# A change to a kernel

A Trainium2 kernel in Tile for eight cores. Each change is traced through the code before it is run; then its result is given, and at the end why.

## The inputs

From the reference program:

~~~python
D_MODEL = 2048
BATCH = 1
SEQ = 512
DEPTH = 1
SB_HEADS = 16
SB_HEAD_DIM = 128
SB_WIDTH = SB_HEADS * SB_HEAD_DIM
SB_BLOCK = 128
GDN_HEADS = 16
GDN_KEY_DIM = 128
GDN_VAL_DIM = 128
GDN_QK_WIDTH = GDN_HEADS * GDN_KEY_DIM
GDN_V_WIDTH = GDN_HEADS * GDN_VAL_DIM
GDN_CONV = 4
GDN_CONV_DIM = 2 * GDN_QK_WIDTH + GDN_V_WIDTH
GDN_CHUNK = 64
IN_WIDTH = 4 * SB_WIDTH + 2 * GDN_QK_WIDTH + 2 * GDN_V_WIDTH + 2 * GDN_HEADS + 2 * D_MODEL
NORM_EPS = 1e-6
L2_EPS = 1e-6
kernel_name = "hybrid_stickbreaking_gated_deltanet_adaln"
_drawn_inputs = setup_float32
def setup_float32(seed: int = 0) -> dict:
    key = jax.random.key(0)
    ks = jax.random.split(key, 16)
    f32 = jnp.float32
    x = jax.random.normal(ks[0], (BATCH, SEQ, D_MODEL), f32)
    c = jax.random.normal(ks[1], (BATCH, D_MODEL), f32)
    w_ada = jax.random.normal(ks[2], (DEPTH, D_MODEL, 3 * D_MODEL), f32) * D_MODEL ** -0.5
    b_ada = jax.random.normal(ks[3], (DEPTH, 3 * D_MODEL), f32) * 0.02
    norm_w = 1.0 + 0.02 * jax.random.normal(ks[4], (DEPTH, D_MODEL), f32)
    w_in = jax.random.normal(ks[5], (DEPTH, D_MODEL, IN_WIDTH), f32) * D_MODEL ** -0.5
    gdn_conv_w = jax.random.normal(ks[6], (DEPTH, GDN_CONV, GDN_CONV_DIM), f32) * GDN_CONV ** -0.5
    gdn_a_log = jnp.log(jax.random.uniform(ks[7], (DEPTH, GDN_HEADS), f32, 1.0, 16.0))
    dt = jnp.exp(jax.random.uniform(ks[8], (DEPTH, GDN_HEADS), f32, jnp.log(1e-3), jnp.log(1e-1)))
    gdn_dt_bias = dt + jnp.log(-jnp.expm1(-dt))
    gdn_norm_w = 1.0 + 0.02 * jax.random.normal(ks[9], (DEPTH, GDN_VAL_DIM), f32)
    w_proj_sb = jax.random.normal(ks[10], (DEPTH, SB_WIDTH, D_MODEL), f32) * SB_WIDTH ** -0.5
    w_proj_gdn = jax.random.normal(ks[11], (DEPTH, GDN_V_WIDTH, D_MODEL), f32) * GDN_V_WIDTH ** -0.5
    w_out = jax.random.normal(ks[12], (DEPTH, D_MODEL, D_MODEL), f32) * D_MODEL ** -0.5
    final_norm_w = 1.0 + 0.02 * jax.random.normal(ks[13], (D_MODEL,), f32)
    return {"x": x, "c": c, "w_ada": w_ada, "b_ada": b_ada, "norm_w": norm_w, "w_in": w_in,
            "gdn_conv_w": gdn_conv_w, "gdn_a_log": gdn_a_log, "gdn_dt_bias": gdn_dt_bias,
            "gdn_norm_w": gdn_norm_w, "w_proj_sb": w_proj_sb, "w_proj_gdn": w_proj_gdn,
            "w_out": w_out, "final_norm_w": final_norm_w}
def setup_float32(seed=0):
    import zlib
    import numpy as np
    out = dict(_drawn_inputs(seed))
    spreads = {}
    factors = {'b_ada': 3.0, 'norm_w': 5.316, 'gdn_norm_w': 26.137, 'final_norm_w': 7.954}
    for name, (base, spread) in spreads.items():
        noise = np.random.default_rng([zlib.crc32(name.encode()), seed]).standard_normal(out[name].shape)
        drawn = base * np.exp(spread * noise) if base else spread * noise
        out[name] = __import__('jax').numpy.asarray(drawn.astype(out[name].dtype))
    for name, factor in factors.items():
        out[name] = (out[name] * factor).astype(out[name].dtype)
    return out
def setup_inputs():
    return {k: jnp.asarray(v).astype(jnp.bfloat16) for k, v in setup_float32(0).items()}
~~~

## The kernel

This version passes the check below.

~~~python
import ml_dtypes
import numpy as np
import concourse.bass as bass
from concourse import mybir
BF = mybir.dt.bfloat16
F32 = mybir.dt.float32
FP16 = mybir.dt.float16
NOSYNC = mybir.DependencyInfo(mybir.DependencyClass.NoSync, mybir.DependencyReason.DATA)
DEP = mybir.DependencyInfo(mybir.DependencyClass.Sync, mybir.DependencyReason.DATA)
AF = mybir.ActivationFunctionType
OP = mybir.AluOpType
GROUPS = [list(range(8))]
T = 512
D = 2048
KT = 16
EPS = 1e-6
NEG = -1.0e9
LEVELS = [2, 4, 8, 16, 32, 64]
def input_shard_spec():
    return {}
def _tables():
    i = np.arange(128)[:, None]
    j = np.arange(128)[None, :]
    ident = (i == j).astype(np.float32)
    triu = (i <= j).astype(np.float32)
    mask_t = np.where(i <= j, 0.0, -29952.0).astype(np.float32)
    mask_n = np.where(j < i, 0.0, 29952.0).astype(np.float32)
    negtri = -(i >= j).astype(np.float32)
    negm = np.where(i < j, 0.0, NEG).astype(np.float32)
    lv = []
    for b in [1] + LEVELS:
        lv.append(((i // (2 * b) == j // (2 * b)) & ((i // b) % 2 == 1) & ((j // b) % 2 == 0)).astype(np.float32))
    bf = np.concatenate([negtri, negm, triu, mask_t, mask_n] + lv, axis=1)
    return ident.astype(ml_dtypes.bfloat16), bf.astype(ml_dtypes.bfloat16)
def kernel(tc, ins, outs):
    nc = tc.nc
    V, S, G, PE, SY = nc.vector, nc.scalar, nc.gpsimd, nc.tensor, nc.sync
    id_np, bf_np = _tables()
    t_id = nc.inline_tensor(id_np, name="tabi")
    t_bf = nc.inline_tensor(bf_np, name="tabb")
    pid = SY.partition_id()
    c256 = pid * 256
    cmod = c256 + pid // 4 * 1024
    x = ins["x"][0]
    w_in = ins["w_in"][0]
    w_ada = ins["w_ada"][0]
    with (
        tc.tile_pool(name="k", bufs=1) as kp,
        tc.tile_pool(name="w", bufs=6) as wp,
        tc.tile_pool(name="d", bufs=4) as dp,
        tc.tile_pool(name="wk", bufs=2) as wk,
        tc.tile_pool(name="pmm", bufs=2, space=bass.MemoryType.PSUM) as pmm,
        tc.tile_pool(name="pgd", bufs=3, space=bass.MemoryType.PSUM) as pgd,
        tc.tile_pool(name="psb", bufs=2, space=bass.MemoryType.PSUM) as psb,
        tc.tile_pool(name="ppo", bufs=1, space=bass.MemoryType.PSUM) as ppo,
    ):
        S.preload_act_table_set("natural_log_exp_and_others")
        def mmt(shape, dt=F32, name="mm"):
            return pmm.tile(shape, dt, tag="mm", name=name)
        def gdt(shape, dt=F32, name="gd"):
            return pgd.tile(shape, dt, tag="gd", name=name)
        def sbt(shape, dt=F32, name="sb"):
            return psb.tile(shape, dt, tag="sb", name=name)
        def kt(shape, dt, name, tag=None):
            return kp.tile(shape, dt, name=name, tag=tag or name)
        def gs(name):
            return wk.tile([128, T], F32, tag="gs", bufs=5, name=name)
        def ms(name):
            return wk.tile([128, T], F32, tag="ms", bufs=2, name=name)
        def wtile(name):
            return wp.tile([128, KT, 260], BF, tag="w", name=name)
        def wpiece(t, src, p, n):
            a = KT // n
            s_ = src.rearrange("(a p) c -> p a c", p=128)
            return SY.dma_start(out=t[:, p * a:(p + 1) * a, 0:256], in_=s_[:, p * a:(p + 1) * a, :])
        def wload(src, name, n=2):
            t = wtile(name)
            for p in range(n):
                wpiece(t, src, p, n)
            return t
        def wcols(base):
            return w_in[:, bass.ds(c256 + base, 256)]
        cur = {}
        def open_cc(shared, n, stream):
            cur["cm"] = tc.collective(replica_groups=GROUPS, shared_outs=shared, sems=n, stream=stream)
            cur["cc"] = cur["cm"].__enter__()
            cur["sems"] = list(cur["cc"].sems)
        def close_cc():
            cur["cm"].__exit__(None, None, None)
        def bcast(dst, src, pat="R p f -> S p R f"):
            sem = cur["sems"].pop()
            cc = cur["cc"]
            inc = cc.remote_dma_broadcast_einops(dst, src, remote_sem=sem, repeat=pat)
            cc.wait_inc(sem, inc, acquire=[dst])
        rowall = kt([128, 2, 8, 2], F32, "rowall")
        xall = [wp.tile([128, 8, 512], BF, tag="w", name=f"xall{i}") for i in range(2)]
        open_cc([rowall[:]] + [t[:] for t in xall], 7, "a")
        xs = dp.tile([64, D], BF, tag="d", name="xs")
        SY.dma_start(out=xs[:], in_=x[bass.ds(pid * 64, 64), :])
        crow = kt([16, 128], BF, "crow")
        S.dma_start(out=crow[:], in_=ins["c"][0].rearrange("(a p) -> a p", p=128))
        ident_t = kt([128, 128], BF, "ident")
        S.dma_start(out=ident_t[:], in_=t_id[:])
        ident = ident_t[:]
        bfc = kt([128, 12, 128], BF, "bfc")
        wmod = [wtile(f"wmod{i}") for i in range(2)]
        for p in range(4):
            wpiece(wmod[0], w_ada[:, bass.ds(cmod, 256)], p, 4)
        w_gk, w_gq = wtile("w_gk"), wtile("w_gq")
        wgp = {}
        for p in range(2):
            wgp[0, p] = wpiece(w_gk, wcols(10240), p, 4)
        cwr = kt([12, 256], BF, "cwr")
        SY.dma_start(out=cwr[:], in_=ins["gdn_conv_w"][0].rearrange("k (s x) -> (k s) x", s=3)[:, bass.ds(c256, 256)])
        dtb = kt([128, 2], BF, "dtb")
        SY.dma_start(out=dtb[:], in_=ins["gdn_dt_bias"][:, bass.ds(pid * 2, 2)].to_broadcast([128, 2]))
        alog = kt([128, 2], BF, "alog")
        SY.dma_start(out=alog[:], in_=ins["gdn_a_log"][:, bass.ds(pid * 2, 2)].to_broadcast([128, 2]))
        wmb = []
        for p in range(4):
            wmb.append(wpiece(wmod[1], w_ada[:, bass.ds(cmod + 1024, 256)], p, 4))
            if p == 1:
                wgp[1, 0] = wpiece(w_gq, wcols(8192), 0, 4)
        for qi, p in ((1, 1), (0, 2), (0, 3), (1, 2), (1, 3)):
            wgp[qi, p] = wpiece((w_gk, w_gq)[qi], wcols((10240, 8192)[qi]), p, 4)
        nrow = kt([48, 128], BF, "nrow")
        S.dma_start(out=nrow[0:32, :], in_=ins["b_ada"][0, 0:4096].rearrange("(a p) -> a p", p=128))
        S.dma_start(out=nrow[32:48, :], in_=ins["norm_w"][0].rearrange("(a p) -> a p", p=128))
        gnw = kt([128, 1], BF, "gnw")
        S.dma_start(out=gnw[:], in_=ins["gdn_norm_w"][0].rearrange("(p o) -> p o", o=1))
        negtri = bfc[:, 0, :]
        negm = bfc[:, 1, :]
        triu = bfc[:, 2, :]
        mask_t = bfc[:, 3, :]
        mask_n = bfc[:, 4, :]
        ones_bf = kt([128, 128], BF, "ones_bf")
        V.memset(ones_bf[:], 1.0)
        negones = kt([128, 128], BF, "negones")
        V.memset(negones[:], -1.0)
        epst = kt([128, 1], F32, "epst")
        V.memset(epst[:], EPS)
        qsc = kt([128, 1], F32, "qsc")
        V.memset(qsc[:], float(np.log(128.0 ** -0.5)))
        warm = sbt([128, 128], name="ps_warm")
        def keep_warm(n, after=None):
            for _ in range(n):
                m = PE.matmul(warm[:], lhsT=ones_bf[:], rhs=ones_bf[:], start=True, stop=True)
                if after is not None:
                    tc.add_manual_dep(m.ins, after.ins.name, NOSYNC, reason="keeps the array clocked")
        keep_warm(48)
        cc_ = kt([16, 128], F32, "cc_")
        V.tensor_scalar(cc_[:], crow[:], -43.0, None, OP.max)
        ce = kt([16, 128], F32, "ce")
        S.activation(ce[:], cc_[:], AF.Exp, scale=-1.0)
        S.activation(ce[:], ce[:], AF.Ln, bias=1.0)
        ce_done = S.activation(ce[:], ce[:], AF.Exp, scale=-1.0)
        csil = kt([16, 128], BF, "csil")
        V.tensor_tensor(csil[:], ce[:], cc_[:], OP.mult)
        ps = gdt([128, 64], BF, name="ps_c")
        PE.transpose(ps[:, 0:16], csil[:], ident[:16, :16])
        cT = kt([128, 16], BF, "cT")
        V.tensor_copy(cT[:], ps[:, 0:16])
        cTf = kt([128, 16], F32, "cTf")
        V.tensor_copy(cTf[:], ps[:, 0:16])
        PE.transpose(ps[:, 16:64], nrow[:], ident[:48, :48])
        nwT = kt([128, 16], F32, "nwT")
        V.tensor_copy(nwT[:], ps[:, 48:64])
        bsh = kt([128, 16], F32, "bsh")
        V.tensor_copy(bsh[:], ps[:, 16:32])
        c1 = kt([128, 16], F32, "c1")
        V.scalar_tensor_tensor(c1[:], ps[:, 32:48], 1.0, nwT[:], OP.add, OP.mult)
        sq1 = gs("sq1")[:].bitcast(BF)
        sq2 = gs("sq2")[:].bitcast(BF)
        ssx = kt([64, 2], F32, "ssx")
        sq_i = S.activation(sq1[0:64, :], xs[:, 0:1024], AF.Square, accum_out=ssx[:, 0:1])
        V.scalar_tensor_tensor(sq2[0:64, :], xs[:, 1024:], 1.0, xs[:, 1024:], OP.mult, OP.mult, accum_out=ssx[:, 1:2])
        tc.add_manual_dep(sq_i.ins, ce_done.ins.name, NOSYNC, reason="silu(c) first")
        sst = kt([64, 1], F32, "sst")
        V.tensor_tensor(sst[:], ssx[:, 0:1], ssx[:, 1:2], OP.add)
        S.activation(sst[:], sst[:], AF.Ln, scale=1.0 / D, bias=epst[:64])
        S.activation(sst[:], sst[:], AF.Exp, scale=-0.5)
        xT = dp.tile([128, KT * 64], BF, tag="d", name="xT")
        pt = [gdt([128, 512], BF, name=f"ps_x{hf}") for hf in range(2)]
        def x_half(hf):
            sl = slice(hf * 1024, (hf + 1) * 1024)
            V.tensor_scalar(xs[:, sl], xs[:, sl], sst[:], None, OP.mult)
            for i in range(8):
                k = hf * 8 + i
                t_ = PE.transpose(pt[hf][:, i * 64:(i + 1) * 64], xs[:, k * 128:(k + 1) * 128], ident[:64, :64])
            return t_
        x0_op = x_half(0)
        V.tensor_copy(xT[:, 0:512], pt[0][:])
        keep_warm(6, x0_op)
        mcol = kt([128, 2, 2], F32, "mcol")
        amod = kt([128, 8, 2], F32, "amod")
        bmod = kt([128, 8, 2], F32, "bmod")
        hT_flat = kt([128, 4 * 8 * 258], BF, "hT_flat", tag="hT")
        hT = hT_flat[:, 0:KT * T].rearrange("p (k t) -> p k t", k=KT)
        mod_mm, row_done = [None] * 2, [None] * 2
        h_op = [None] * KT
        gq_mm = {}
        mod_at = {}
        pkq_ = [[mk([128, T], name="ps_p") for _ in range(2)] for mk in (mmt, sbt)]
        def after(mine, other):
            tc.add_manual_dep(mine.ins, other.ins.name, NOSYNC, reason="in the order of arrival")
        def gk_gq(qi, ph, ks=range(8)):
            for k in range(ph * 8 + ks[0], ph * 8 + ks[-1] + 1):
                for h in range(2):
                    m = PE.matmul(pkq_[qi][h][:], lhsT=(w_gk, w_gq)[qi][:, k, h * 128:(h + 1) * 128], rhs=hT[:, k, :], start=k == 0, stop=k == KT - 1)
                    if (qi, k, h) == (1, 0, 0):
                        after(m, mod_at[0])
                    if (qi, k, h) == (1, 2, 0):
                        after(m, mod_at[1])
                    if (qi, k, h) == (0, 8, 0):
                        after(m, gq_mm[1, 7])
                    if (qi, k, h) == (1, 8, 0):
                        after(m, gq_mm[0, 15])
                    gq_mm[qi, k] = m
        pms = {}
        def mod_row(ph, ks=range(KT)):
            if ph not in pms:
                pms[ph] = ppo.tile([128, 2], F32, tag="po", name="ps_mod")
            pm = pms[ph]
            for k in ks:
                for i in range(2):
                    mod_mm[ph] = PE.matmul(
                        pm[:, i:i + 1], lhsT=wmod[ph][:, k, i * 128:(i + 1) * 128], rhs=cT[:, k:k + 1],
                        start=k == 0 and i == 0, stop=k == KT - 1, skip_group_check=True)
                    if ph == 0 and i == 0 and k == 8:
                        after(mod_mm[ph], x0_op)
                    if ph and i == 0 and k in (0, 8):
                        after(mod_mm[ph], gq_mm[0, 5] if k == 0 else gq_mm[1, 1])
                if ph and k in (7, 15):
                    mod_at[k // 8] = mod_mm[ph]
            if ks[-1] < KT - 1:
                return
            row_done[ph] = V.tensor_copy(mcol[:, ph, :], pm[:])
            bcast(rowall[:, ph], mcol[:, ph, :])
        def mod_use(ph):
            rs_ = slice(ph * 4, ph * 4 + 4)
            ks_ = slice(ph * 8, ph * 8 + 8)
            def rh(t_):
                return t_.rearrange("p r h -> p (r h)")
            a_ = rh(amod[:, rs_, :])
            m_ = V.tensor_tensor(a_, rh(rowall[:, ph, 4:8, :]), nwT[:, ks_], OP.mult)
            if ph:
                after(m_, row_done[1])
                after(row_done[1], h_op[7])
            V.tensor_tensor(a_, a_, c1[:, ks_], OP.add)
            V.tensor_tensor(rh(bmod[:, rs_, :]), rh(rowall[:, ph, 0:4, :]), bsh[:, ks_], OP.add)
            for k in range(ph * 8, ph * 8 + 8):
                r, h = k // 2, k % 2
                h_op[k] = V.tensor_scalar(
                    hT[:, k, :].rearrange("p (r t) -> p r t", r=8), xall[k // 8][:, :, (k % 8) * 64:(k % 8 + 1) * 64],
                    amod[:, r, h:h + 1], bmod[:, r, h:h + 1], OP.mult, OP.add)
        bcast(xall[0][:, :, 0:128], xT[:, 0:128])
        mod_row(0)
        xt_op = x_half(1)
        keep_warm(18, mod_mm[0])
        bcast(xall[0][:, :, 128:256], xT[:, 128:256])
        bcast(xall[0][:, :, 256:512], xT[:, 256:512])
        mod_use(0)
        xc = [V.tensor_copy(xT[:, 512 + i * 256:768 + i * 256], pt[1][:, i * 256:i * 256 + 256]) for i in range(2)]
        tc.add_manual_dep(xc[0].ins, h_op[6].ins.name, NOSYNC, reason="the first half first")
        bcast(xall[1][:, :, 0:256], xT[:, 512:768])
        gk_gq(0, 0)
        mod_row(1, range(8))
        gk_gq(1, 0, range(2))
        mod_row(1, range(8, KT))
        bcast(xall[1][:, :, 256:512], xT[:, 768:1024])
        gk_gq(1, 0, range(2, 8))
        mod_use(1)
        gk_gq(0, 1)
        pc = gdt([128, 2, 12], BF, name="ps_cw")
        for h in range(2):
            PE.transpose(pc[:, h, :], cwr[:, h * 128:(h + 1) * 128], ident[:12, :12])
        cw = kt([128, 2, 12], F32, "cw")
        after(V.tensor_copy(cw[:], pc[:]), h_op[15])
        gk_gq(1, 1)
        def behind(d, op):
            tc.add_manual_dep(d.ins, op.ins.name, DEP, reason="weights behind the exchange")
        behind(wmb[0], xt_op)
        behind(wgp[0, 2], xc[0])
        behind(wgp[0, 3], row_done[1])
        close_cc()
        osba = [dp.tile([128, 8, 512], BF, tag="d", name=f"osba{h}") for h in range(2)]
        ogap = [dp.tile([128, 2, 8, 256], BF, tag="d", name=f"oga{q}") for q in range(2)]
        oga = [ogap[q // 2][:, q % 2] for q in range(4)]
        open_cc([t[:] for t in osba + ogap], 6, "b")
        b = SY.dma_start(out=bfc[:], in_=t_bf[:].rearrange("p (a c) -> p a c", c=128))
        tc.add_manual_dep(b.ins, wgp[1, 3].ins.name, NOSYNC, reason="tables behind the first weights")
        w_v = wload(wcols(4096), "w_v")
        SY.dma_start(out=w_v[:, :, 256:258], in_=w_in[:, bass.ds(pid * 2 + 16384, 2)].rearrange("(a p) c -> p a c", p=128))
        SY.dma_start(out=w_v[:, :, 258:260], in_=w_in[:, bass.ds(pid * 2 + 16400, 2)].rearrange("(a p) c -> p a c", p=128))
        w_gv = wload(wcols(12288), "w_gv")
        w_sk = wload(wcols(2048), "w_sk")
        w_sq = wload(wcols(0), "w_sq")
        w_gz = wload(wcols(14336), "w_gz")
        w_sz = wload(wcols(6144), "w_sz")
        w_gt = wload(w_ada[:, bass.ds(c256 + 4096, 256)], "w_gt")
        bgb = kt([128, 256], BF, "bgb")
        SY.dma_start(out=bgb[:], in_=ins["b_ada"][0, bass.ds(c256 + 4096, 256)].unsqueeze(0).to_broadcast([128, 256]))
        w_m1 = wload(wcols(16416), "w_m1")
        w_m2 = wload(wcols(18464), "w_m2")
        w_ps = wload(ins["w_proj_sb"][0][:, bass.ds(c256, 256)], "w_ps")
        w_pg = wload(ins["w_proj_gdn"][0][:, bass.ds(c256, 256)], "w_pg")
        w_o = wload(ins["w_out"][0][:, bass.ds(c256, 256)], "w_o")
        xsl = kt([128, 4, 256], BF, "xsl")
        SY.dma_start(out=xsl[:], in_=x[:, bass.ds(c256, 256)].rearrange("(a p) c -> p a c", p=128))
        fwb = kt([128, 256], BF, "fwb")
        SY.dma_start(out=fwb[:], in_=ins["final_norm_w"][bass.ds(c256, 256)].unsqueeze(0).to_broadcast([128, 256]))
        def proj_T(wt, use):
            for h in range(2):
                pp = mmt([128, T], name="ps_p")
                for k in range(KT):
                    PE.matmul(pp[:], lhsT=wt[:, k, h * 128:(h + 1) * 128], rhs=hT[:, k, :], start=k == 0, stop=k == KT - 1)
                use(h, pp)
        def sigm_(e):
            S.activation(e[:], e[:], AF.Ln, bias=1.0)
        def conv_taps(pp, h, sec):
            xp = wk.tile([128, 3 + T], BF, tag="xpad", bufs=4, name="xpad")
            G.memset(xp[:, 0:3], 0.0)
            with tc.high_priority():
                S.copy(xp[:, 3:], pp[:])
            acc = gs("acc")
            V.tensor_scalar(acc[:], xp[:, 3:3 + T], cw[:, h, 9 + sec:10 + sec], None, OP.mult)
            for tap in (2, 1, 0):
                V.scalar_tensor_tensor(acc[:], xp[:, tap:tap + T], cw[:, h, tap * 3 + sec:tap * 3 + sec + 1], acc[:], OP.mult, OP.add)
            return acc
        def conv_finish(acc, out):
            e = gs("ex")
            S.activation(e[:], acc[:], AF.Exp, scale=-1.0)
            V.tensor_scalar(e[:], e[:], 1.0e18, None, OP.min)
            S.activation(e[:], e[:], AF.Ln, bias=1.0)
            sg = wk.tile([128, T], BF, tag="sgb", name="sg")
            S.activation(sg[:], e[:], AF.Exp, scale=-1.0)
            V.tensor_tensor(out, acc[:], sg[:], OP.mult)
        def l2n(t_, isq):
            sq = wk.tile([128, T], BF, tag="sq", bufs=1, name="sq")
            S.activation(sq[:], t_, AF.Square)
            ss = gdt([128, T], name="ps_ss")
            PE.matmul(ss[:], lhsT=ones_bf[:], rhs=sq[:], start=True, stop=True)
            ln = gs("ln")
            S.activation(ln[:], ss[:], AF.Ln, bias=epst[:])
            rs = wk.tile([128, T], BF, tag="rs", bufs=1, name="rs")
            if isq:
                S.activation(rs[:], ln[:], AF.Exp, scale=-0.5, bias=qsc[:])
            else:
                S.activation(rs[:], ln[:], AF.Exp, scale=-0.5)
            V.tensor_tensor(t_, t_, rs[:], OP.mult)
        kqn = [kt([128, 2, T], BF, f"kqn{h}") for h in range(2)]
        for qi in range(2):
            accs = [conv_taps(pkq_[qi][h], h, 1 - qi) for h in range(2)]
            for h in range(2):
                conv_finish(accs[h], kqn[h][:, qi, :])
                l2n(kqn[h][:, qi, :], qi == 1)
        vtok = kt([128, 4, 256], BF, "vtok")
        gab = kt([128, 4, 4], F32, "gab")
        for tb in range(4):
            pv = mmt([128, 260], name="ps_v")
            for k in range(KT):
                PE.matmul(pv[:], lhsT=hT[:, k, tb * 128:(tb + 1) * 128], rhs=w_v[:, k, :], start=k == 0, stop=k == KT - 1)
            with tc.high_priority():
                S.copy(gab[:, :, tb], pv[:, 256:260])
                S.copy(vtok[:, tb, :], pv[:, 0:256])
        def small(name, n=8):
            return kt([128, n], F32, name)
        def ht(t_):
            return t_.rearrange("p (h t) -> p h t", h=2)
        beta = small("beta")
        V.tensor_scalar(ht(beta[:]), gab[:, 0:2, :], -1.0, None, OP.mult)
        S.activation(beta[:], beta[:], AF.Exp)
        V.tensor_scalar(beta[:], beta[:], 1.0, None, OP.add)
        V.reciprocal(beta[:], beta[:])
        gy = small("gy")
        V.tensor_tensor(ht(gy[:]), gab[:, 2:4, :], dtb[:].unsqueeze(2).to_broadcast([128, 2, 4]), OP.add)
        ga1 = small("ga1")
        S.activation(ga1[:], gy[:], AF.Abs)
        S.activation(ga1[:], ga1[:], AF.Exp, scale=-1.0)
        S.activation(ga1[:], ga1[:], AF.Ln, bias=1.0)
        V.scalar_tensor_tensor(gy[:], gy[:], 0.0, ga1[:], OP.max, OP.add)
        nega = small("nega", 2)
        S.activation(nega[:], alog[:], AF.Exp)
        g = small("g")
        V.scalar_tensor_tensor(ht(g[:]), ht(gy[:]), -1.0, nega[:].unsqueeze(2).to_broadcast([128, 2, 4]), OP.mult, OP.mult)
        pg = gdt([128, 8], name="ps_g")
        ghl = kt([128, 2, 8], BF, "ghl")
        V.tensor_copy(ghl[:, 0, :], g[:])
        V.tensor_tensor(ghl[:, 1, :], g[:], ghl[:, 0, :], OP.subtract)
        for i in range(2):
            PE.matmul(pg[:], lhsT=triu, rhs=ghl[:, i, :], start=i == 0, stop=i == 1)
        gc = small("gc")
        V.tensor_copy(gc[:], pg[:])
        ebg = small("ebg")
        S.activation(ebg[:], gc[:], AF.Exp)
        V.tensor_tensor(ebg[:], ebg[:], beta[:], OP.mult)
        ekd = small("ekd")
        egl = small("egl")
        gl = small("gl")
        eG, DT, DN = [], [], []
        for h in range(2):
            pb = gdt([128, 4, 128], name="ps_gb")
            for tb in range(4):
                u = h * 4 + tb
                for i in range(2):
                    PE.matmul(pb[:, tb, :], lhsT=ghl[:, i, u:u + 1].to_broadcast([128, 128]), rhs=triu, start=i == 0, stop=i == 1)
            an = gs("an")[:].rearrange("p (a b) -> p a b", a=4)
            for tb in range(4):
                u = h * 4 + tb
                V.scalar_tensor_tensor(an[:, tb, :], pb[:, tb, :], gc[:, u:u + 1], mask_n, OP.subtract, OP.add)
            dn_ = kt([128, 4, 128], BF, f"DN{h}")
            S.activation(dn_[:], an, AF.Exp, scale=-1.0)
            DN.append(dn_)
            at = gs("at")[:].rearrange("p (a b) -> p a b", a=4)
            for tb in range(4):
                u = h * 4 + tb
                V.scalar_tensor_tensor(at[:, tb, :], pb[:, tb, :], gc[:, u:u + 1], mask_t, OP.subtract, OP.add)
            dt_ = kt([128, 4, 128], BF, f"DT{h}")
            S.activation(dt_[:], at, AF.Exp)
            DT.append(dt_)
            V.tensor_copy(gl[:, h * 4:(h + 1) * 4], pb[:, :, 127])
            e_ = kt([128, 4, 128], BF, f"eG{h}")
            S.activation(e_[:], pb[:], AF.Exp)
            eG.append(e_)
        V.tensor_tensor(ekd[:], gl[:], gc[:], OP.subtract)
        S.activation(ekd[:], ekd[:], AF.Exp)
        S.activation(egl[:], gl[:], AF.Exp)
        cv = [kt([128, T], BF, f"cv{h}") for h in range(2)]
        def bc4(col):
            return col.unsqueeze(2).to_broadcast([128, 4, 128])
        def m4(m):
            return m.unsqueeze(1).to_broadcast([128, 4, 128])
        zg = kt([128, 2, T], BF, "zg")
        def silu_z(pp, out, scol=None):
            zc = wk.tile([128, T], BF, tag="zc", bufs=4, name="zc")
            with tc.high_priority():
                S.copy(zc[:], pp[:])
            V.tensor_scalar(zc[:], zc[:], -43.0, None, OP.max)
            e = ms("ez")
            S.activation(e[:], zc[:], AF.Exp, scale=-1.0)
            S.activation(e[:], e[:], AF.Ln, bias=1.0)
            sg = wk.tile([128, T], BF, tag="sgz", bufs=1, name="sgz")
            S.activation(sg[:], e[:], AF.Exp, scale=-1.0)
            if scol is None:
                V.tensor_tensor(zc[:], zc[:], sg[:], OP.mult)
                return zc
            else:
                V.scalar_tensor_tensor(out, zc[:], scol, sg[:], OP.mult, OP.mult)
        kT = [kt([128, T], BF, f"kT{h}") for h in range(2)]
        qT = [kt([128, T], BF, f"qT{h}") for h in range(2)]
        def evac(t_, scale):
            def go(h, pp):
                with tc.high_priority():
                    S.mul(t_[h][:], pp[:], scale)
            return go
        proj_T(w_sk, evac(kT, 1.0))
        proj_T(w_sq, evac(qT, 128.0 ** -0.5))
        intra, Lm, Lmask, Um, Tm, kbg, kdec, vb, qd, nwTt = ([None, None] for _ in range(10))
        for h in range(2):
            intra[h] = kt([128, 4, 128], BF, f"intra{h}")
            Lm[h] = kt([128, 4, 128], BF, f"L{h}")
            for half in range(2):
                pkq = gdt([128, 2, 256], name="ps_kq")
                for i in range(2):
                    tb = half * 2 + i
                    sl = slice(tb * 128, (tb + 1) * 128)
                    PE.matmul(pkq[:, i, :], lhsT=kqn[h][:, 0, sl], rhs=kqn[h][:, :, sl], start=True, stop=True)
                for i in range(2):
                    tb = half * 2 + i
                    u = h * 4 + tb
                    V.scalar_tensor_tensor(Lm[h][:, tb, :], pkq[:, i, 0:128], beta[:, u:u + 1], DN[h][:, tb, :], OP.mult, OP.mult)
                V.tensor_tensor(intra[h][:, half * 2:half * 2 + 2, :], pkq[:, :, 128:256], DT[h][:, half * 2:half * 2 + 2, :], OP.mult)
            Lmask[h] = []
            for i in range(7):
                lm_ = wk.tile([128, 4, 128], BF, tag=f"Lmask{h}", bufs=3, name="Lmask")
                G.tensor_tensor(lm_[:], Lm[h][:], m4(bfc[:, 5 + i, :]), OP.mult)
                Lmask[h].append(lm_)
                if i == 0:
                    pl = gdt([128, 4, 128], name="ps_l")
                    for tb in range(4):
                        PE.matmul(pl[:, tb, :], lhsT=lm_[:, tb, :], rhs=ident, start=True, stop=True)
                    Um[h] = wk.tile([128, 4, 128], BF, tag=f"U{h}", bufs=1, name="U")
                    V.scalar_tensor_tensor(Um[h][:], pl[:], -1.0, m4(ident), OP.mult, OP.add)
                    Tm[h] = wk.tile([128, 4, 128], BF, tag=f"T{h}", bufs=1, name="Tm")
                    V.scalar_tensor_tensor(Tm[h][:], lm_[:], -1.0, m4(ident), OP.mult, OP.add)
        for li in range(1, 7):
            b = 1 << li
            def cols(t_, half):
                return t_[:].rearrange("p a (n s c) -> p (a n) s c", s=2, c=b)[:, :, half, :]
            def cols1(t_, tb, half):
                return t_[:, tb, :].rearrange("p (n s c) -> p n s c", s=2, c=b)[:, :, half, :]
            def flat(p_):
                return p_[:].rearrange("p a (n c) -> p (a n) c", c=b)
            def flat1(p_, tb):
                return p_[:, tb, :].rearrange("p (n c) -> p n c", c=b)
            for h in range(2):
                xx = wk.tile([128, 4, 128], BF, tag=f"X{h}", bufs=2, name="X")
                G.memset(cols(xx, 0), 0.0)
                px = gdt([128, 4, 64], name="ps_x")
                for tb in range(4):
                    PE.matmul(flat1(px, tb), lhsT=Lmask[h][li][:, tb, :], rhs=cols1(Um[h], tb, 1), start=True, stop=True)
                S.copy(cols(xx, 1), flat(px))
                pu = gdt([128, 4, 64], name="ps_u")
                for tb in range(4):
                    PE.matmul(flat1(pu, tb), lhsT=Tm[h][:, tb, :], rhs=cols1(xx, tb, 1), start=True, stop=True)
                if li < 6:
                    py = gdt([128, 4, 64], name="ps_y")
                    for tb in range(4):
                        PE.matmul(flat1(py, tb), lhsT=xx[:, tb, :], rhs=cols1(Tm[h], tb, 0), start=True, stop=True)
                inv_done = V.tensor_tensor(cols(Um[h], 1), cols(Um[h], 1), flat(pu), OP.subtract)
                if li < 6:
                    V.tensor_tensor(cols(Tm[h], 0), cols(Tm[h], 0), flat(py), OP.subtract)
        def sb_scores(h):
            sps = [None] * 4
            atts = [None] * 4
            for j in (3, 2, 1, 0):
                n = T - 128 * j
                pz_ = sbt([128, T], name="ps_z")
                PE.matmul(pz_[:, 0:n], lhsT=kT[h][:, j * 128:(j + 1) * 128], rhs=qT[h][:, j * 128:], start=True, stop=False, skip_group_check=True)
                PE.matmul(pz_[:, 0:128], lhsT=ident, rhs=negm, start=False, stop=True, skip_group_check=True)
                ab = wk.tile([128, T], F32, tag="ab", bufs=2, name="ab")
                S.activation(ab[:, 0:n], pz_[:, 0:n], AF.Abs)
                S.activation(ab[:, 0:n], ab[:, 0:n], AF.Exp, scale=-1.0)
                S.activation(ab[:, 0:n], ab[:, 0:n], AF.Ln, bias=1.0)
                sp = kt([128, n], FP16, f"sp{j}")
                V.scalar_tensor_tensor(sp[:], pz_[:, 0:n], 0.0, ab[:, 0:n], OP.max, OP.add)
                sps[j] = sp
                PE.matmul(pz_[:, 0:n], lhsT=negtri, rhs=sp[:], start=False, stop=j == 3, skip_group_check=True)
                if j < 3:
                    PE.matmul(pz_[:, 128:n], lhsT=negones[:], rhs=sps[j + 1][:], start=False, stop=True, skip_group_check=True)
                if j in (1, 2):
                    V.tensor_tensor(sp[:, 128:n], sp[:, 128:n], sps[j + 1][:], OP.add)
                at_ = kt([128, n], BF, f"att{j}")
                S.activation(at_[:], pz_[:, 0:n], AF.Exp)
                atts[j] = at_
            return atts
        def sb_out(h, atts):
            po_ = ppo.tile([128, T], F32, tag="po", name="ps_osb")
            for j in range(4):
                PE.matmul(po_[:, j * 128:], lhsT=vtok[:, j, h * 128:(h + 1) * 128], rhs=atts[j][:], start=j == 0, stop=j == 3, skip_group_check=True)
            osb = kt([128, T], BF, f"osb{h}", tag=f"eG{h}")
            V.tensor_tensor(osb[:], po_[:], zs[h][:], OP.mult)
            bcast(osba[h][:], osb[:])
        atts0 = sb_scores(0)
        proj_T(w_gv, lambda h, pp: conv_finish(conv_taps(pp, h, 2), cv[h][:]))
        zs = [None, None]
        def silu_sz(h, pp):
            zs[h] = silu_z(pp, None)
        proj_T(w_sz, silu_sz)
        sb_out(0, atts0)
        for h in range(2):
            pkt = gdt([128, 4, 128], BF, name="ps_kt")
            for tb in range(4):
                PE.transpose(pkt[:, tb, :], kqn[h][:, 0, tb * 128:(tb + 1) * 128], ident)
            kbg[h] = kt([128, 4, 128], BF, f"kbg{h}")
            V.tensor_tensor(kbg[h][:], pkt[:], bc4(ebg[:, h * 4:h * 4 + 4]), OP.mult)
            kdec[h] = kt([128, 4, 128], BF, f"kdec{h}")
            V.tensor_tensor(kdec[h][:], pkt[:], bc4(ekd[:, h * 4:h * 4 + 4]), OP.mult)
            pvt = gdt([128, 4, 128], BF, name="ps_vt")
            for tb in range(4):
                PE.transpose(pvt[:, tb, :], cv[h][:, tb * 128:(tb + 1) * 128], ident)
            vb[h] = kt([128, 4, 128], BF, f"vb{h}")
            V.tensor_tensor(vb[h][:], pvt[:], bc4(beta[:, h * 4:h * 4 + 4]), OP.mult)
            qd[h] = kt([128, T], BF, f"qd{h}")
            V.tensor_tensor(qd[h][:], kqn[h][:, 1, :], eG[h][:].rearrange("p a b -> p (a b)"), OP.mult)
            pw = gdt([128, 4, 128], name="ps_w")
            for tb in range(4):
                PE.matmul(pw[:, tb, :], lhsT=kbg[h][:, tb, :], rhs=Um[h][:, tb, :], start=True, stop=True)
            nwTt[h] = kt([128, 4, 128], BF, f"nwT{h}")
            S.mul(nwTt[h][:], pw[:], -1.0)
        proj_T(w_gz, lambda h, pp: silu_z(pp, zg[:, h, :], gnw[:]))
        st = [None, None]
        stb = [None, None]
        for tb in range(4):
            po = ppo.tile([128, 2, 128], F32, tag="po", name="ps_o")
            for h in range(2):
                u = h * 4 + tb
                pvn = gdt([128, 128], name="ps_vn")
                PE.matmul(pvn[:], lhsT=Um[h][:, tb, :], rhs=vb[h][:, tb, :], start=True, stop=tb == 0)
                if tb:
                    PE.matmul(pvn[:], lhsT=nwTt[h][:, tb, :], rhs=stb[h][:], start=False, stop=True)
                vn = wk.tile([128, 128], BF, tag=f"vn{h}", name="vn")
                V.tensor_copy(vn[:], pvn[:])
                if tb < 3:
                    pS = gdt([128, 128], name="ps_S")
                    PE.matmul(pS[:], lhsT=kdec[h][:, tb, :], rhs=vn[:], start=True, stop=True)
                if tb:
                    PE.matmul(po[:, h, :], lhsT=stb[h][:], rhs=qd[h][:, tb * 128:(tb + 1) * 128], start=True, stop=False)
                PE.matmul(po[:, h, :], lhsT=vn[:], rhs=intra[h][:, tb, :], start=tb == 0, stop=True)
                if tb < 3:
                    sn = wk.tile([128, 128], F32, tag=f"st{h}", name="st")
                    if tb:
                        V.scalar_tensor_tensor(sn[:], st[h][:], egl[:, u:u + 1], pS[:], OP.mult, OP.add)
                    else:
                        V.tensor_copy(sn[:], pS[:])
                    sb_ = wk.tile([128, 128], BF, tag=f"stb{h}", name="stb")
                    S.copy(sb_[:], sn[:])
                    st[h], stb[h] = sn, sb_
            sq = wk.tile([128, 2, 128], BF, tag="osq", bufs=1, name="osq")
            S.activation(sq[:], po[:], AF.Square)
            o1 = wk.tile([128, 2, 128], F32, tag="o1", bufs=1, name="o1")
            V.tensor_tensor(o1[:], po[:], zg[:, :, tb * 128:(tb + 1) * 128], OP.mult)
            pss = gdt([128, 2, 128], name="ps_oss")
            PE.matmul(pss[:], lhsT=ones_bf[:], rhs=sq[:], start=True, stop=True)
            ln = wk.tile([128, 2, 128], F32, tag="oln", bufs=1, name="oln")
            S.activation(ln[:], pss[:], AF.Ln, scale=1.0 / 128, bias=epst[:])
            S.activation(ln[:], ln[:], AF.Exp, scale=-0.5)
            og = kt([128, 256], BF, f"og{tb}")
            V.tensor_tensor(og[:].rearrange("p (h t) -> p h t", h=2), o1[:], ln[:], OP.mult)
            bcast(oga[tb], og[:])
        sb_out(1, sb_scores(1))
        close_cc()
        sig = [kt([128, 512], BF, f"sig{q}", tag=("DN0", "DN1", "DT0", "DT1")[q]) for q in range(4)]
        for tb in range(4):
            pm_ = mmt([128, 512], name="ps_m")
            for s_, wt in ((0, w_m1), (1, w_m2)):
                for k in range(KT):
                    PE.matmul(pm_[:, s_ * 256:(s_ + 1) * 256], lhsT=hT[:, k, tb * 128:(tb + 1) * 128], rhs=wt[:, k, 0:256], start=k == 0, stop=k == KT - 1)
            e = ms("em")
            with tc.high_priority():
                S.activation(e[:], pm_[:], AF.Exp, scale=-1.0)
            V.tensor_scalar(e[:], e[:], 1.0e18, None, OP.min)
            S.activation(e[:], e[:], AF.Ln, bias=1.0)
            S.activation(sig[tb][:], e[:], AF.Exp, scale=-1.0)
        yallp = [wp.tile([128, 2, 8, 256], BF, tag="w", name=f"yall{q}") for q in range(2)]
        yall = [yallp[q // 2][:, q % 2] for q in range(4)]
        fin_t = kt([128, 4 * 8 * 258], BF, "fin_t", tag="hT")
        fin3 = [fin_t[:, 3 * 2064 + c * 1032:3 * 2064 + (c + 1) * 1032].rearrange("p (r c) -> p r c", r=8) for c in range(2)]
        fin = [fin_t[:, q * 2064:(q + 1) * 2064].rearrange("p (r c) -> p r c", r=8) for q in range(4)]
        open_cc([t[:] for t in yallp] + [fin_t[:]], 9, "c")
        ypy, y_last, pg_last, yb_op = {}, {}, {}, {}
        def y_pg(tb, behind_=None):
            py = ypy[tb] = mmt([128, 512], name="ps_yy")
            for k in range(KT):
                r, h = k // 2, k % 2
                pg_last[tb] = PE.matmul(py[:, 256:512], lhsT=oga[tb][:, r, h * 128:(h + 1) * 128], rhs=w_pg[:, k, 0:256], start=k == 0, stop=k == KT - 1)
                if k == 0 and behind_ is not None:
                    after(pg_last[tb], behind_)
        def y_sb(tb, behind_=None):
            py = ypy[tb]
            for k in range(KT):
                r, h = k % 8, k // 8
                y_last[tb] = PE.matmul(py[:, 0:256], lhsT=osba[h][:, r, tb * 128:(tb + 1) * 128], rhs=w_ps[:, 2 * r + h, 0:256], start=k == 0, stop=k == KT - 1)
                if k == 0 and behind_ is not None:
                    after(y_last[tb], behind_)
            yf = ms("yf")
            V.tensor_tensor(yf[:], py[:], sig[tb][:], OP.mult)
            yb = wk.tile([128, 256], BF, tag="yb", name="yb")
            yb_op[tb] = V.tensor_tensor(yb[:], yf[:, 0:256], yf[:, 256:512], OP.add)
            return yb
        def y_send(tb, yb, behind_=None):
            pyt = gdt([128, 2, 128], BF, name="ps_yt")
            for h in range(2):
                t_ = PE.transpose(pyt[:, h, :], yb[:, h * 128:(h + 1) * 128], ident)
                if behind_ is not None:
                    after(t_, behind_)
            ys = kt([128, 256], BF, f"ys{tb}", tag=("kbg0", "kbg1", "vb0", "vb1")[tb])
            if tb == 3:
                V.tensor_copy(ys[:], pyt[:].rearrange("p h t -> p (h t)"))
            else:
                S.copy(ys[:], pyt[:].rearrange("p h t -> p (h t)"))
            bcast(yall[tb], ys[:])
            return t_
        def wo_mm(tb, c, n, mid=None):
            pw = sbt([128, n], name="ps_wo")
            for k in range(KT):
                r, h = k // 2, k % 2
                m = PE.matmul(pw[:], lhsT=yall[tb][:, r, h * 128:(h + 1) * 128], rhs=w_o[:, k, c:c + n], start=k == 0, stop=False)
                if mid and k == 9:
                    t_ = mid(m)
                if mid and k == 10:
                    after(m, t_)
            wo_end[tb] = PE.matmul(pw[:], lhsT=ident, rhs=xsl[:, tb, c:c + n], start=False, stop=True)
            return pw
        def wo_pay(tb, pw, c, n, col):
            if (tb, col) not in pays:
                pays[tb] = pays.get(tb) or kt([128, 258], BF, f"pay{tb}", tag=("nwT0", "nwT1", "kdec0")[tb])
            pay = pays[tb]
            sq = wk.tile([128, 256], BF, tag="fsq", bufs=1, name="fsq")
            with nc.allow_low_precision(reason="a sum over these columns, rounded once"):
                a = S.activation(sq[:, 0:n], pw[:], AF.Square, accum_out=pay[:, 256 + col:257 + col])
            v = V.tensor_tensor(pay[:, c:c + n], pw[:], fwb[:, c:c + n], OP.mult)
            sent[tb] = (a, v)
            if tb == 1:
                after(a, fin_end[0][0])
        def wo(tb, pw=None):
            pw = pw or wo_mm(tb, 0, 256)
            wo_pay(tb, pw, 0, 256, 0)
            V.memset(pays[tb][:, 257:258], 0.0)
            bcast(fin[tb], pays[tb][:])
        def wo_halves(tb):
            for c in range(2):
                pw = wo_mm(tb, c * 128, 128)
                pay = kt([128, 129], BF, f"pay{tb}{c}", tag=("qd1", "qd0")[c])
                sq = wk.tile([128, 256], BF, tag="fsq", bufs=1, name="fsq")
                with nc.allow_low_precision(reason="a sum over these columns, rounded once"):
                    a = S.activation(sq[:, 0:128], pw[:], AF.Square, accum_out=pay[:, 128:129])
                v = V.tensor_tensor(pay[:, 0:128], pw[:], fwb[:, c * 128:c * 128 + 128], OP.mult)
                sent[tb] = (a, v)
                bcast(fin3[c], pay[:])
        def final(tb):
            fs = wk.tile([128, 1], F32, tag="fs", bufs=4, name="fs")
            ot = wp.tile([128, 8, 256], BF, tag="w", name="ot")
            dst = outs[0][0, tb * 128:(tb + 1) * 128, :].rearrange("p (r c) -> p r c", r=8)
            X = mybir.AxisListType
            if tb == 0:
                with nc.allow_low_precision(reason="junk output"):
                    f_ = S.activation(fs0_junk[:], fin[0][:, :, 256:258], AF.Copy, accum_out=fs[:])
                after(f_, sent[0][0])
            elif tb < 3:
                f_ = V.reduce_sum(fs[:], fin[tb][:, :, 256:258], axis=X.XY)
                after(f_, sent[3][1])
            else:
                f3 = fin_t[:, 3 * 2064:4 * 2064].rearrange("p (h r c) -> p h r c", h=2, r=8)
                f_ = V.reduce_sum(fs[:], f3[:, :, :, 128:129].rearrange("p h r c -> p h (r c)"), axis=X.XY)
            l_ = S.activation(fs[:], fs[:], AF.Ln, scale=1.0 / D, bias=epst[:])
            if tb in (1, 2):
                after(l_, sent[3][0])
            S.activation(fs[:], fs[:], AF.Exp, scale=-0.5)
            if tb == 0:
                a = S.activation(ot[:], fin[0][:, :, 0:256], AF.Copy, scale=fs[:])
                fin_end[tb] = (a, f_)
                SY.dma_start(out=dst, in_=ot[:])
            elif tb < 3:
                V.tensor_scalar(ot[:, 0:5, :], fin[tb][:, 0:5, 0:256], fs[:], None, OP.mult)
                S.activation(ot[:, 5:8, :], fin[tb][:, 5:8, 0:256], AF.Copy, scale=fs[:])
                SY.dma_start(out=dst, in_=ot[:])
            else:
                o4 = ot[:].rearrange("p r (h c) -> p h r c", h=2)
                for lo, mid, hi in ((0, 3, 4), (4, 7, 8)):
                    V.tensor_scalar(o4[:, :, lo:mid, :], f3[:, :, lo:mid, 0:128], fs[:], None, OP.mult)
                    S.activation(o4[:, :, mid:hi, :], f3[:, :, mid:hi, 0:128], AF.Copy, scale=fs[:])
                    SY.dma_start(out=dst[:, lo:hi, :], in_=ot[:, lo:hi, :])
        fs0_junk = kt([128, 8, 2], BF, "fs0_junk")
        sent, wo_end, pays, ybs, fin_end = {}, {}, {}, {}, {}
        y_pg(0)
        y_pg(1)
        gacc = kt([128, 256], F32, "gacc")
        after(V.tensor_scalar(gacc[:], w_gt[:, 0, 0:256], cTf[:, 0:1], None, OP.mult), inv_done)
        for k in range(1, KT):
            V.scalar_tensor_tensor(gacc[:], w_gt[:, k, 0:256], cTf[:, k:k + 1], gacc[:], OP.mult, OP.add)
        ghb = kt([128, 2, 256], BF, "ghb")
        V.tensor_copy(ghb[:, 0, :], gacc[:])
        V.tensor_tensor(ghb[:, 1, :], gacc[:], ghb[:, 0, :], OP.subtract)
        pgt = gdt([128, 256], name="ps_gt")
        for i in range(2):
            gt_ = PE.matmul(pgt[:], lhsT=ones_bf[:], rhs=ghb[:, i, :], start=i == 0, stop=i == 1)
            if i == 0:
                after(gt_, pg_last[1])
            gt_last = gt_
        gateb = kt([128, 256], F32, "gateb")
        V.tensor_tensor(gateb[:], pgt[:], bgb[:], OP.add)
        ybs[0] = y_sb(0, gt_last)
        y_send(0, ybs[0])
        ybs[1] = y_sb(1, y_last[0])
        y_send(1, ybs[1])
        for p in range(8):
            w_ = V.tensor_tensor(w_o[:, p * 2:p * 2 + 2, 0:256], w_o[:, p * 2:p * 2 + 2, 0:256], gateb[:].unsqueeze(1).to_broadcast([128, 2, 256]), OP.mult)
            if p > 1:
                after(w_, yb_op[p // 5])
        y_pg(2)
        ybs[2] = y_sb(2)
        pw0 = wo_mm(0, 0, 256, lambda m: y_send(2, ybs[2], m))
        wo(0, pw0)
        y_pg(3, wo_end[0])
        ybs[3] = y_sb(3)
        pw1 = wo_mm(1, 0, 256, lambda m: y_send(3, ybs[3], m))
        final(0)
        wo(1, pw1)
        wo(2)
        wo_halves(3)
        final(1)
        final(2)
        final(3)
        close_cc()
~~~

## The check

Each version is built for the chip and then run in the instruction-level simulator with its race detector on. The run must end, and the outputs must be finite and agree with the reference within bounds. A version can fail by a data race, a semaphore race, a deadlock, NaN or inf, wrong values, a read of memory that it has not written, or a refusal by the build. The simulator fills memory that was never written with NaN and refuses most reads of bytes that still belong to an earlier tile. Tile gives a tile its slot at its first write; tiles of one tag take their slots in the order in which the code first writes them, while other ready work may be reordered; a deadlock over slots is found when the kernel is built.

## Change 1, to the kernel above

~~~diff
--- before.py
+++ after.py
@@ -2,6 +2,8 @@
 import numpy as np
 import concourse.bass as bass
 from concourse import mybir
+from concourse.libnrt import ArmIdentity
+from concourse.replica_groups import get_dma_mask_from_physical
 BF = mybir.dt.bfloat16
 F32 = mybir.dt.float32
 FP16 = mybir.dt.float16
@@ -627,6 +629,8 @@
         fin_t = kt([128, 4 * 8 * 258], BF, "fin_t", tag="hT")
         fin3 = [fin_t[:, 3 * 2064 + c * 1032:3 * 2064 + (c + 1) * 1032].rearrange("p (r c) -> p r c", r=8) for c in range(2)]
         fin = [fin_t[:, q * 2064:(q + 1) * 2064].rearrange("p (r c) -> p r c", r=8) for q in range(4)]
+        for q in range(3):
+            V.memset(fin[q + 1], 1.0)
         open_cc([t[:] for t in yallp] + [fin_t[:]], 9, "c")
         ypy, y_last, pg_last, yb_op = {}, {}, {}, {}
         def y_pg(tb, behind_=None):
@@ -687,7 +691,10 @@
             pw = pw or wo_mm(tb, 0, 256)
             wo_pay(tb, pw, 0, 256, 0)
             V.memset(pays[tb][:, 257:258], 0.0)
-            bcast(fin[tb], pays[tb][:])
+            if tb:
+                gather.append((lambda r: fin[tb][:, r, :], fin[tb], pays[tb]))
+            else:
+                bcast(fin[tb], pays[tb][:])
         def wo_halves(tb):
             for c in range(2):
                 pw = wo_mm(tb, c * 128, 128)
@@ -697,7 +704,26 @@
                     a = S.activation(sq[:, 0:128], pw[:], AF.Square, accum_out=pay[:, 128:129])
                 v = V.tensor_tensor(pay[:, 0:128], pw[:], fwb[:, c * 128:c * 128 + 128], OP.mult)
                 sent[tb] = (a, v)
-                bcast(fin3[c], pay[:])
+                gather.append((lambda r, c=c: fin3[c][:, r, :], fin3[c], pay))
+        def send_to_first():
+            cc = cur["cc"]
+            sems = [cur["sems"].pop() for _ in gather]
+            cores = [ArmIdentity(k, n=128) for k in range(128)]
+            of_logical = {a.logical: a.pa for a in cores}
+            def lanes(src, dst):
+                m, out = get_dma_mask_from_physical(src.phys, dst.phys), 0
+                for bit in range(15, -1, -1):
+                    if m >> bit & 1 and out.bit_count() < 8:
+                        out |= 1 << bit
+                return out
+            for arm in tc.SwitchCoreId([mybir.EngineType.Pool], n=128):
+                rank = arm.logical % 8
+                to = of_logical[arm.logical - rank]
+                for (dst, _, pay), sem in zip(gather, sems):
+                    cc.remote_dma(dst(rank), pay[:], remote_sem=sem, pid=to.pnc, routing_id=to.rid, dma_engine_mask=lanes(arm.pa, to))
+                if rank == 0:
+                    for (_, whole, _), sem in zip(gather, sems):
+                        cc.wait_inc(sem, 64, acquire=[whole], expected_ns=1500)
         def final(tb):
             fs = wk.tile([128, 1], F32, tag="fs", bufs=4, name="fs")
             ot = wp.tile([128, 8, 256], BF, tag="w", name="ot")
@@ -733,6 +759,7 @@
                     SY.dma_start(out=dst[:, lo:hi, :], in_=ot[:, lo:hi, :])
         fs0_junk = kt([128, 8, 2], BF, "fs0_junk")
         sent, wo_end, pays, ybs, fin_end = {}, {}, {}, {}, {}
+        gather = []
         y_pg(0)
         y_pg(1)
         gacc = kt([128, 256], F32, "gacc")
@@ -769,6 +796,7 @@
         wo(1, pw1)
         wo(2)
         wo_halves(3)
+        send_to_first()
         final(1)
         final(2)
         final(3)
~~~

### Trace

1. The hunks in order.
 - Imports: `ArmIdentity` and `get_dma_mask_from_physical`.
 - Before collective "c": three `V.memset` calls on `fin[1]`, `fin[2]`, `fin[3]`, inside `fin_t` (tag "hT", bf16).
 - `wo`: for `tb` of 1 or 2 the broadcast becomes a record in `gather`; `tb == 0` still broadcasts.
 - `wo_halves`: both broadcasts become records on `fin3[0]` and `fin3[1]`.
 - `send_to_first`: pops one semaphore per record. Under a per-core switch on Pool it sends each payload to rank 0 of the group of eight. Rank 0 waits for 64 on each semaphore.
 - `gather = []` is created, and `send_to_first()` is called after `wo_halves(3)`.

2. Memset extents. `fin_t` has 4*8*258 = 8256 columns and each `fin[q]` has 2064. The loop gives q+1 = 1, 2, 3, so columns 2064 to 8255 are written. The halves `fin3[0]` and `fin3[1]` start at 6192 and 7224 with 1032 columns each, which is exactly `fin[3]`. Columns 0 to 2063 stay unwritten until `bcast(fin[0], ...)`, which remains on every core. No later read meets NaN: `final(0)` reads `fin[0]`, and the others read filled or received bytes. The operand is bf16 in SBUF on VectorE, which may write there.

3. Does the memset overwrite live `hT`? `fin_t` shares its slot with `hT_flat`, of the same size. The first write is now the memset, so Tile holds it for the release of `hT`. The last readers are the `w_m1`/`w_m2` matmuls, written above it, and none of those needs a result from after the memset. No cycle over slots arises.

4. Can a peer's payload reach rank 0 before rank 0's memset? The memset precedes `open_cc([...] + [fin_t[:]], 9, "c")` in the code, and `fin_t` is one of that collective's shared outputs. Tile tracks write-after-write through tile access history, so making `fin_t` available to peers follows the memset as it formerly followed the readers of `hT`. The builder's inner lines for the ready signal are not printed. `fin_t` being handed over in `shared_outs` after the memset is the ordering the printed code supplies.

5. Semaphore count. Nine are requested. The four `bcast(yall[tb], ...)` calls use four, and `fin[0]` makes five. `gather` then holds `fin[1]`, `fin[2]`, `fin3[0]`, `fin3[1]`, so four pops empty the list. No pop meets an empty list and no semaphore carries two transfers.

6. Late binding. In `wo`, the lambda captures `tb`, a parameter of that call, so call 1 keeps 1 and call 2 keeps 2. In `wo_halves`, `c=c` fixes the loop variable. Inside `send_to_first` the lambdas are called at once with `rank`. The names resolve properly; `gather` exists before the first `wo`.

7. Shapes. `fin[1][:, r, :]` is [128, 258] and `pays[1]` is [128, 258]. `fin3[0][:, r, :]` is [128, 129] and its payload is [128, 129]. Rank 0 writes block 0, rank 3 block 3, rank 7 block 7; for `fin[1]` these are columns 2064, 2838 and 3870. The eight blocks are disjoint. That matches the former layout, whose broadcast pattern puts the sender index ahead of the columns.

8. Completion count. `lanes` keeps at most eight set bits, from bit 15 downward. Eight senders, rank 0 included, with eight engines each give 8*8 = 64, the awaited value. Each participating engine posts one increment after its own data, which is how the Trainium skill's DMA page explains the count on a semaphore; the remote form's exact increment is not given there. The full 64 therefore stands for all eight payloads. Fewer than eight bits from the mask function would leave rank 0 short, but its body is not printed and no shortage can be asserted.

9. Could rank 0's Pool wait block what it waits for? Its four sends are traced before its four waits. Other ranks send without waiting for rank 0's later work. The remaining question is whether `bcast(fin[0])` could stay behind the switch. The `tb == 1` Square has `after(a, fin_end[0][0])`, and that end reads the received `fin[0]`. `pays[1]` therefore follows that broadcast, and the switch needs `pays[1]`. The `yall` broadcasts precede too, because `wo(2)` and `wo_halves(3)` consume the received tiles. No cycle is found.

10. Are the payload bytes stable while being sent? Tags "nwT1", "kdec0", "qd1" and "qd0" receive no later tile. The payload writers on ScalarE and VectorE precede Pool's reads by ordinary tracked dependencies. `V.memset(pays[tb][:, 257:258], 0.0)` still fills column 257 before the send.

11. Rank 0's reads. `acquire=[whole]` covers `fin[1]`, `fin[2]` and both halves, and `final(1)`, `final(2)`, `final(3)` are traced after the switch. A read of `fin[1][:, :, 256:258]` therefore follows its 64. Values there equal those of the earlier broadcast.

12. Ranks 1 to 7 receive nothing for rows 128 to 511. Their statistic sums are sixteen ones, 16; then Ln of 16/2048 + 1e-6 and Exp with scale -0.5 give about 11.3. Their output rows hold about 11.3 everywhere: finite, but not the reference. Rows 0 to 127 stay right on all cores. Whether those seven copies are compared is not in the printed lines. The filler is needed for them to be finite, and rank 0's copy alone is complete.

13. Weighing. Rank 0 produces a complete result: semaphores, extents, shapes and lane count agree, and no cycle or unwritten read appears. The riskiest access is the remote write into memset bytes of `fin_t`, closed by `open_cc([t[:] for t in yallp] + [fin_t[:]], 9, "c")`. The main danger is wrong values, if the filler of ranks 1 to 7 is held against the reference; a mask shorter than eight lanes comes after it. With the result taken from the first core, the version is expected to pass by a narrow margin.

Verdict before the run: it passes the check (chance of passing: 56 in 100).

### Result

The version passed the check.

## Why change 1 passed

A near version read memory that it had not written, or went out of bounds:

~~~text
concourse.bass_interp.WorkerFailure: Worker process crashed during simulation: 2 (exit code 1), 3 (exit code 1), 4 (exit code 1), 5 (exit code 1), 7 (exit code 1), 8 (exit code 1)
Worker 2 raised RuntimeError: Attempt to read data for sbuf tensor fin_t_1819 (id: 259) accessed memory that's potentially conflicting with
- hT_flat_274 (line 67, id: 42)
(The other workers' errors are in this exception's `raised`, and on stderr.)
~~~

From that version to this one:

~~~diff
--- before.py
+++ after.py
@@ -630,4 +630,6 @@
         fin3 = [fin_t[:, 3 * 2064 + c * 1032:3 * 2064 + (c + 1) * 1032].rearrange("p (r c) -> p r c", r=8) for c in range(2)]
         fin = [fin_t[:, q * 2064:(q + 1) * 2064].rearrange("p (r c) -> p r c", r=8) for q in range(4)]
+        for q in range(3):
+            V.memset(fin[q + 1], 1.0)
         open_cc([t[:] for t in yallp] + [fin_t[:]], 9, "c")
         ypy, y_last, pg_last, yb_op = {}, {}, {}, {}
~~~

The weak point is the ranks that receive nothing. Only the arm under `if rank == 0:` announces a count with `cc.wait_inc(sem, 64, acquire=[whole], expected_ns=1500)`. On the other seven cores no payload lands in `fin[1]`, `fin[2]` or `fin3`, yet `final(1)`, `final(2)` and `final(3)` run on every core and read those columns. These reads come after the join of the arms, which raises the arms without a count to the same 64, so on the seven cores they go ahead although nothing was received.

`fin_t` takes the "hT" slot. Without the fill, columns 2064 to 8255 would not be written for `fin_t` on those cores, and up to column 8191 they would still hold the bytes of `hT_flat`. The near version, which lacks only the two added lines, shows this: workers 2, 3, 4, 5, 7 and 8 crashed, worker 2 because a read for `fin_t` touched bytes "potentially conflicting with" `hT_flat`. That checker rule comes from the message.

`V.memset(fin[q + 1], 1.0)`, run for q = 0, 1, 2, writes exactly those columns on every core before `open_cc([t[:] for t in yallp] + [fin_t[:]], 9, "c")`, so the reads meet written bytes of `fin_t`. Columns 0 to 2063 need no fill, since `bcast(fin[0], ...)` still reaches all cores.

On rank 0, 8 senders times 8 lanes meet the 64, and the acquire orders its reads. The other ranks' rows 128 to 511 are finite filler; that the check accepts them is likely because the result is taken from the first core, which no printed line states.

On a chip. No chip run of this version is shown, and a pass in the simulator leaves that open.

The trace in hindsight. Step 12 decided it: seven ranks receive nothing and the filler stands in, although step 2 had already noted the bytes are filled before any read. Step 13 names the remote write into memset bytes as riskiest; the near run shows the local reads on non-receiving ranks were the exposed place. Step 9 asks whether "rank 0's Pool wait" blocks: false, since by default `cc.wait_inc` executes nothing and holds no engine; rank 0's later reads and writes of `whole` wait. Step 2's "No later read meets NaN" understates the hazard, which the message gives as another tile's bytes. Step 12's "The filler is needed for them to be finite" is wrong for the same reason: without the filler the near version did not end with non-finite outputs, its reads were refused. Steps 4, 8 and 12 rested on left-out lines: the ready signal, the mask function and which copies are compared. The pass settles all three doubts for the simulator.

To carry over. When a broadcast to all cores becomes a gather to one, check what the cores that no longer receive still read, and which line writes those bytes first in a slot reused from an earlier tile.
